# A change to a kernel

A Trainium2 kernel in raw Bass. Each change is traced through the code before it is run; then its result is given, and at the end why.

## The inputs

From the reference program:

~~~python
D_MODEL = 1024
BATCH = 1
SEQ = 256
DEPTH = 1
CHUNK = 64
Q_BLOCK = 128
MEM_LEN = 256
EPS = 1e-6
MLA_HEADS = 4
MLA_Q_RANK = 256
MLA_KV_RANK = 128
MLA_NOPE = 64
MLA_ROPE = 32
MLA_V = 128
ROPE_THETA = 10000.0
FOX_HEADS = 4
FOX_DIM = 64
CHK_HEADS = 4
CHK_DIM = 64
CHK_LEFT = 8
BAND = (CHK_LEFT + 1) * CHUNK
REL_MAX = 128
REL_SIZE = (CHUNK - 1) + REL_MAX + 1
A_WIDTH = MLA_HEADS * MLA_V
B_WIDTH = FOX_HEADS * FOX_DIM
C_WIDTH = CHK_HEADS * CHK_DIM
MIX_WIDTH = A_WIDTH + B_WIDTH + C_WIDTH
IN_SIZES = (MLA_Q_RANK, MLA_KV_RANK, MLA_ROPE,
            B_WIDTH, B_WIDTH, B_WIDTH, FOX_HEADS,
            C_WIDTH, C_WIDTH, C_WIDTH)
IN_WIDTH = sum(IN_SIZES)
IN_SPLIT_POINTS = tuple(int(v) for v in np.cumsum(IN_SIZES)[:-1])
CROSS_HEADS = 4
CROSS_DIM = 128
CROSS_WIDTH = CROSS_HEADS * CROSS_DIM
FFN_HIDDEN = ((-(-(8 * D_MODEL) // 3) + 255) // 256) * 256
DEPTH_2 = 2
N_EVEN = (DEPTH_2 + 1) // 2
N_ODD = DEPTH_2 // 2
GM_GROUPS = 4
GM_CH = D_MODEL // 8
def setup_inputs(seed=0):
    out = dict(first_inputs(seed))
    for name, value in second_inputs(seed + 1).items():
        if name != "x":
            out[name + "_2"] = value
    return out
def setup_inputs(seed=0):
    import zlib
    import numpy as np
    out = dict(_drawn_inputs(seed))
    spreads = {}
    factors = {'norm_cross': 8.0,
     'norm_mem': 6.01,
     'norm_mix_2': 5.898,
     'norm_ffn_2': 38.6,
     'ev_g_v_2': 41.723,
     'ev_b_s_2': 30.842,
     'ev_pool_scale_2': 22.169,
     'od_lam_q1_2': 64.0,
     'od_lam_k1_2': 64.0,
     'od_lam_q2_2': 131.375,
     'od_lam_k2_2': 7.397,
     'od_g_sub_2': 200.0,
     'final_norm_2': 22.5,
     'norm_ffn': 5.046}
    for name, (base, spread) in spreads.items():
        noise = np.random.default_rng([zlib.crc32(name.encode()), seed]).standard_normal(out[name].shape)
        drawn = base * np.exp(spread * noise) if base else spread * noise
        out[name] = jnp.asarray(drawn.astype(out[name].dtype))
    for name, factor in factors.items():
        out[name] = (out[name] * factor).astype(out[name].dtype)
    return out
~~~

## The kernel

This version passes the check below. Parts that the changes do not touch are left out, as marked.

~~~python
from contextlib import ExitStack
import numpy as np
import concourse.bass as bass
from concourse import mybir
P = 128
D = 1024
KT = D // P
T = 256
NB = T // P
EPS = 1e-6
NEG = -1e30
MLA_H, NOPE, ROPE, MLA_V = 4, 64, 32, 128
QK = NOPE + ROPE
FFN = 2816
FT = FFN // P
HEADS8, TOPK, NKEYS = 8, 16, 128
# ... lines 17 to 31 left out
SLOT = 4096
# ... lines 33 to 38 left out
CHOICE_TILES, GATE_TILES = 14, 12
# ... lines 40 to 43 left out
FILLERS = {("y", 0): 11, ("cross", 1): 8, ("ffn", 1): 8, ("mix_0", 0): 18, ("peer_0", 1): 10, ("sub", 0): 18, ("peer_1", 1): 10,
           "mix_1": 20, ("gu", 0): 6, ("probs", 0): 6, ("probs", 6): 6, ("probs", 8): 9, ("values", 4): 5, ("values", 6): 5, ("values", 15): 5}
COLS = {}
_at = 0
for _name, _n in (("norm_mix", 8), ("q_norm", 2), ("kv_norm", 1), ("out_norm", 8), ("norm_cross", 8),
                  ("norm_mem", 8), ("norm_ffn", 8), ("final_norm", 8), ("ada_b", 96),
                  ("norm_mix_2", 16), ("norm_ffn_2", 16), ("g_v", 4), ("pool_scale", 4), ("b_s", 4),
                  ("g_sub", 1), ("final_norm_2", 8), ("f_bias", 4)):
    COLS[_name] = (_at, _n)
    _at += _n
NCOLS = _at
def _plan():
    order = [("win", i) for i in range(5)] + [("mla",), ("ck",), ("cv",), ("wo", 0), ("wo", 1), ("wcq",), ("wco",)]
    order += [("gu", i) for i in range(FT // 2)] + [("down", i) for i in range(6)]
    order += [("ev", 0), ("ev", 1), ("ev", 2), ("evs",), ("evo", 0), ("evo", 1)] + [("pq", 0, i) for i in range(4)]
    order += [("od", i) for i in range(6)] + [("odo", 0), ("odo", 1)] + [("pq", 1, i) for i in range(4)]
# ... lines 60 to 66 stand in the diff
BLOCKS_A = 59
BUFFER = [b % 3 if b < BLOCKS_A else (b - BLOCKS_A) % 7 for b in range(ADA_BLOCKS)]
assert sum(BLOCKS_BEHIND.values()) == ADA_BLOCKS
SIZE = {("mla",): 2 * 384 + 768, ("evs",): 1024, ("down", 5): 2048}
SIZE |= {("win", i): KT * (WIN[i + 1] - WIN[i]) for i in range(5)}
# ... lines 72 to 77 left out
def program(nc, d, out):
    ctx = ExitStack()
    with ctx:
        def sb(name, n, dt=F32):
            return ctx.enter_context(nc.sbuf_tensor(name, [P, n], dt))
        sems = {}
        def sem(name):
            if name not in sems:
                sems[name] = ctx.enter_context(nc.semaphore(name))
            return sems[name]
        shared = (("HN", NB * D), ("HT", KT * T), ("ring", SLOTS * SLOT),
                  ("arena", T * NKEYS))
        with ExitStack() as whole_floats:
            hn_flat, ht_flat, ring, arena = [whole_floats.enter_context(nc.sbuf_tensor(name, [P, n], F32))[:, :] for name, n in shared]
        hn_r, ht_r, ring_r = [sb(f"{name}_rounded", n, F32R)[:, :] for name, n in shared[:3]]
# ... lines 93 to 100 stand in the diff
        cols = sb("cols", NCOLS)
        ident = sb("ident", P)[:, :]
        iota = sb("iota", P)[:, :]
        MOD = sb("MOD", 96)
        vec = sb("vec", 64)
        stat = sb("stat", 3 * 80)
        small = sb("small", 64)
        slots_t = sb("slots_t", 3 * T)[:, :].rearrange("p (a t) -> p a t", a=3)
        pos_i = sb("pos_i", NB, I32)
        ps = ctx.enter_context(nc.psum_tensor("ps", [P, 8, 512], F32))
        def col(name, i=0, n=None):
            a, w = COLS[name]
            return cols[:, a + i:a + i + (w if n is None else n)]
        class Region:
            def __init__(self, at=0):
                self.at = at
            def take(self, n, dt=None):
                a = arena[:, self.at:self.at + n]
                self.at += n
                assert self.at <= T * NKEYS, self.at
                return a if dt is None else a.bitcast(dt)
        def bc(a, n):
            return a.unsqueeze(2).to_broadcast([a.shape[0], a.shape[1], n])
        def r3(a, n):
            return a.rearrange("p (a b) -> p a b", a=n)
        w_high = r3(parts_r[:, 0:2 * SLOT], 2)
        ht_parts = [r3(parts_r[:, i * KT * T:(i + 1) * KT * T], KT) for i in (4, 5)]
        split_no = {name: i for i, name in enumerate(IN_PARTS)}
        one = Region()
        causal = r3(one.take(2 * T), NB)
        chunked = r3(one.take(2 * T), NB)
        tri = r3(one.take(2 * T), NB)
        rot = r3(one.take(2 * ROPE), NB)
        relb = one.take(2 * 4 * T).rearrange("p (b h k) -> p b h k", b=2, h=4)
        start_reuse = one.at
        pa = r3(one.take(2 * 416), NB)
        fqk = r3(one.take(4 * T), 4)
        pc = r3(one.take(2 * 260), NB)
        cqk = r3(one.take(4 * T), 4)
        pe_ = r3(one.take(2 * 256), NB)
        lat_n = r3(one.take(2 * 384), NB)
        lat_t = r3(one.take(3 * T), 3)
        mq = r3(one.take(2 * 384), NB)
        mq_t = r3(one.take(4 * T), 4)
        mkv = r3(one.take(2 * 768), NB)
# ... lines 146 to 157 stand in the diff
        ada_block = [arena[:, ada_at + i * D:ada_at + (i + 1) * D] for i in range(3)]
        c_row = arena[:, ada_at + 3 * D:ada_at + 4 * D]
        one.take(ada_at + 4 * D - one.at)
        cross_k = r3(one.take(4 * T), 4)
        cross_v = r3(one.take(2 * 512), NB)
        cross_q, cross_t = fqk, mq_t
        cross_o = r3(cqk.rearrange("p a b -> p (a b)"), NB)
        ffn = Region()
        ffn.take(2 * FT * T)
        act_high, act_low = [r3(act_parts_r[:, i * FT * T:(i + 1) * FT * T], FT) for i in range(2)]
        silu_g = r3(ffn.take(2 * 512), 2)
        diag_f = ffn.take(D)
        assert ffn.at <= parts_at
        x_rows = r3(arena[:, parts_at:parts_at + 2 * D], NB)
# ... lines 172 to 239 left out
        def norm(src, dst, segs, junk=None):
            return dict(src=src, dst=dst, segs=segs, junk=junk or dst)
        whole = [(0, D)]
        NORMS = {
# ... lines 244 to 258 left out
        at = 0
# ... lines 260 to 273 left out
        def unit_of(kind, b, g=0):
# ... lines 275 to 292 left out
            elif kind == "chk":
# ... lines 294 to 298 left out
                u["scale"], u["dv"], u["mask"] = 0.125, 64, "rel"
                u["out"] = ymix[:, b, 768:1024]
            elif kind == "cross":
                u["qk"] = [[(cross_q[:, h, b * P:(b + 1) * P], cross_k[:, h, :])] for h in range(4)]
                u["v"] = lambda kb, h: cross_v[:, kb, h * P:(h + 1) * P]
                u["scale"], u["dv"], u["mask"] = float(P) ** -0.5, 128, None
                u["out"] = cross_o[:, b, :]
            else:
# ... lines 307 to 311 left out
                u["scale"], u["dv"], u["mask"] = 0.125, 128, causal_3
# ... lines 313 to 321 left out
                sbuf, pbuf, ptbuf = (s_buf3, p_buf3, pt_buf3) if u["kind"] == "diff" else (s_buf, p_buf, pt_buf)
                u["s"], u["p"], u["pt"] = sbuf[:, n % 2], pbuf[:, n % 2], ptbuf[:, n % 2]
                n += 1
# ... lines 325 to 330 stand in the diff
        def weights_low(name):
# ... lines 332 to 338 stand in the diff
        def tile(name):
            return ps[:, tile_no[name] % 8, :]
# ... lines 341 to 360 left out
        act_l = r3(hn_r[:, 0:512], 2)
        act_h = r3(hn_r[:, 512:1024], 2)
# ... lines 363 to 373 left out
        def _(pe):
            def claim(name):
                i = len(tile_no)
                tile_no[name] = i
                if i >= 8:
                    pe.wait_ge(sem(f"drained{i % 8}"), i // 8)
                return ps[:, i % 8, :]
            def publish(ins, name):
                ins.then_inc(sem(f"filled{tile_no[name] % 8}"), 1)
                return sem(f"filled{tile_no[name] % 8}"), tile_no[name] // 8 + 1
            def in_parts(out_, w, x, first, last):
                for i, (p, q) in enumerate(((w[0], x[0]), (w[0], x[1]), (w[1], x[0]))):
                    mm = pe.matmul(out_, p, q, start=(first and i == 0), stop=(last and i == 2))
                return mm
# ... lines 388 to 397 stand in the diff
                        for k in range(KT):
# ... lines 399 to 414 stand in the diff
                    for k in range(nk):
                        if norm is not None and k % 4 == 0:
                            wait_drained(pe, (norm, b, k))
                        if ready is not None:
                            ready(b, k)
                        mm = pe.matmul(t[:, 0:n], src[:, k, b * P:(b + 1) * P], w[:, k, :],
                                       start=(k == 0), stop=(k == nk - 1))
                    released[chunk] = publish(mm, (name, b))
            def turned(chunk, name, src, w, n, norm=None):
                for i in range(n // 256):
                    t = claim((name, i))
                    for j in range(2):
                        for k in range(KT):
                            if norm is not None and i == j == k % 4 == 0:
                                for b in range(NB):
                                    wait_drained(pe, (norm, b, k))
                            mm = pe.matmul(t[:, j * T:(j + 1) * T], w[:, k, i * 256 + j * P:i * 256 + (j + 1) * P],
                                           src[:, k, :], start=(k == 0), stop=(k == KT - 1))
                    released[chunk] = publish(mm, (name, i))
            def fill(t, name):
                for _ in range(FILLERS.get(name, 0)):
                    pe.matmul(t[:, 0:P], ident, iota, start=True, stop=True)
            def turn(norm, nk=KT):
                n = NORMS[norm]
                for b in range(NB):
                    for i in range(0, nk, 4):
                        t = claim((norm, b, i))
# ... lines 442 to 463 left out
            def turn_probs(u):
                for half in range(2):
# ... lines 466 to 473 left out
                    publish(mm, ("pt", u["no"], half))
            def values(u):
                t = claim(("o", u["no"]))
# ... lines 477 to 482 left out
                publish(mm, ("o", u["no"]))
# ... lines 484 to 491 left out
            def spread(name, diag, n=8):
                pe.wait_ge(sem("diag"), SPREADS[name] + 1)
                for i in range(0, n, 4):
                    t = claim(("spread", name, i))
                    for k in range(i, i + 4):
                        mm = pe.matmul(t[:, (k - i) * P:(k - i + 1) * P], ones, diag[:, k * P:(k + 1) * P], start=True, stop=True)
                    publish(mm, ("spread", name, i))
            pe.wait_ge(sem("consts"), 48)
# ... lines 500 to 509 stand in the diff
                    turn("mem")
            wait_weights(pe, ("mla",))
            w = weights(("mla",))
            rows(("mla",), "mq", lat_t, r3(w[:, 0:768], 2), 384, 2, norm="lat")
            for half in range(2):
                for b in range(NB):
                    t = claim(("mkv", half, b))
# ... lines 517 to 529 stand in the diff
            pe.wait_ge(sem("masks"), 64)
            attention(ATT["self"])
            turn("y")
            for i in range(2):
                wait_weights(pe, ("wo", i))
                rows(("wo", i), ("wo", i), HT, r3(weights(("wo", i)), KT), 512, norm=None if i else "y")
            turn("cross")
            wait_weights(pe, ("wcq",))
            turned(("wcq",), "wcq", HT, r3(weights(("wcq",)), KT), 512, norm="cross")
            pe.wait_ge(sem("stored"), STORED["wcq"])
# ... lines 540 to 544 left out
            w = r3(weights(("wco",)), 4)
            for b in range(NB):
                for half in range(2):
                    t = claim(("wco", b, half))
                    for k in range(4):
                        mm = pe.matmul(t, cross_t[:, k, b * P:(b + 1) * P], w[:, k, half * 512:(half + 1) * 512],
                                       start=(k == 0), stop=(k == 3))
# ... lines 552 to 558 stand in the diff
                    spread("end1", diag_f)
                name = ("down", c)
                nk = 4 if c < 5 else 2
                w = parts(name, nk)
                pe.wait_ge(sem("act_ready"), (4 * c + nk) // 2)
                for k in range(nk):
                    kt = 4 * c + k
                    for b in range(NB):
                        for half in range(2):
                            mm = in_parts(down[2 * b + half], [a[:, kt, b * P:(b + 1) * P] for a in (act_high, act_low)],
                                          [p[:, k, half * 512:(half + 1) * 512] for p in w], kt == 0, kt == FT - 1)
                            if kt == FT - 1:
                                released[name] = publish(mm, ("down", b, half))
                if c < 5:
                    mm.then_inc(sem("down_read"), 1)
                    released[name] = (sem("down_read"), c + 1)
            def experts(l):
                turn(f"peer_{l}")
                def key_scores(h):
                    pe.wait_ge(sem("stored"), STORED[f"pq_{l}_{h}"])
                    t = claim((f"sc_{l}", h))
# ... lines 580 to 583 left out
                    publish(mm, (f"sc_{l}", h))
# ... lines 585 to 690 left out
            pe.wait_ge(sem("stored"), STORED["ev"])
# ... lines 692 to 718 left out
            wait_weights(pe, ("od", 0))
# ... lines 720 to 726 left out
            pe.wait_ge(sem("stored"), STORED["od"])
# ... lines 728 to 740 left out
        def _(act):
            own = [0]
            def step(ins):
                own[0] += 1
                ins.then_inc(sem("act_steps"), 1)
            def settle():
                act.wait_ge(sem("act_steps"), own[0])
            def root(name, x=None, arrived=None):
                n = NORMS[name]
                ns = len(n["segs"])
                for b in range(NB):
# ... lines 752 to 759 left out
                    for i, j, width in widths(n["segs"]):
                        ins = act.activation(rms[:, c + i:c + j], ss[:, c + i:c + j], ACT.Sqrt, bias=vec[:, 58:59] if name == "sub" else eps,
                                             scale=1.0 / width)
# ... lines 763 to 782 left out
            def stored(name):
# ... lines 784 to 786 left out
                act.sem_inc(sem("stored"), 1)
# ... lines 788 to 791 left out
            def high_part(name):
                n = split_no[name]
                wait_weights(act, name)
                if n >= 2:
                    s, v = released[IN_PARTS[n - 2]]
                    act.wait_ge(s, v)
                act.activation(weights_high(name), weights(name), ACT.Copy).then_inc(sem("weights_high"), 1)
# ... lines 799 to 817 left out
            act.wait_ge(sem("made"), 3)
            load_table(ACT.Sqrt)
            root("mix", arrived="x_loaded")
# ... lines 821 to 826 stand in the diff
            act.wait_ge(sem(f"drained{i % 8}"), i // 8 + 1)
# ... lines 828 to 847 stand in the diff
            step(act.activation(fz[:, 2], fz[:, 1], ACT.Exp))
            settle()
            act.activation(fz[:, 3], fz[:, 2], ACT.Ln, bias=unit).then_inc(sem("forget_ln"), 1)
            load_table(ACT.Exp)
            for name, dst in (("mq_t", mq_t), ("mk_t", mk_t)):
                for b in range(NB):
                    put(dst[0:QK, :, b * P:(b + 1) * P], (name, b, 0), src=lambda t: r3(t[0:QK, :], 4))
# ... lines 855 to 857 left out
            for b in range(NB):
                put(cross_v[:, b, :], ("cv", b))
            stored("cv")
# ... lines 861 to 867 left out
            high_part(("gu", 0))
            load_table(ACT.Exp)
            for i in range(2):
                put(cross_q[:, 2 * i:2 * i + 2].rearrange("p a t -> p (a t)"), ("wcq", i))
            stored("wcq")
            attention(ATT["cross"])
            load_table(ACT.Sqrt)
            for b in range(NB):
                put(cross_t[:, :, b * P:(b + 1) * P], ("cross_t", b, 0), src=lambda t: r3(t, 4))
# ... lines 877 to 879 left out
            high_part(("gu", 1))
            root("ffn", "wco")
            for i in range(FT // 2):
                if i >= 2:
                    act.wait_ge(sem("act_ready"), i - 1)
                put(silu_g[:, i % 2], (("gu", i), 0), ACT.Silu)
                t = tile_no[(("gu", i), 0)]
                act.wait_ge(sem(f"drained{t % 8}"), t // 8 + 1)
                act.sem_inc(sem("silu"), 1)
                high_part(IN_PARTS[i + 2])
            for c in range(2, 6):
                high_part(("down", c))
            load_table(ACT.Sqrt)
            end, mix = NORMS["end1"]["col"], NORMS["mix_0"]["col"]
            for b in range(NB):
                act.wait_ge(sem("x_ready"), X_READY["down"] - NB + b + 1)
# ... lines 896 to 901 left out
                act.activation(HN[:, b, :], x_rows[:, b, :], ACT.Square, accum_out=ss[:, mix + b:mix + b + 1]).then_inc(sem("end_squares"), 1)
# ... lines 903 to 906 left out
            def sub_squares(b):
                act.wait_ge(sem("y_ready"), 2 + b)
                for i, (lo, hi) in enumerate(sub["segs"]):
                    c = sub["col"] + 8 * b + i
                    step(act.activation(HN[:, b, lo:hi], do[:, b, lo:hi], ACT.Square, accum_out=ss[:, c:c + 1]))
            def sub_root(b):
                c = slice(sub["col"] + 8 * b, sub["col"] + 8 * b + 8)
                settle()
                act.activation(rms[:, c], ss[:, c], ACT.Sqrt, bias=vec[:, 58:59], scale=1.0 / P).then_inc(sem("rooted"), 1)
            def experts(l):
# ... lines 917 to 929 left out
                def keep_scores(n):
                    act.wait_ge(sem("expert_scored"), l * TILES + n + 1)
                    dst = early[:, n] if n < CHOICE_TILES else meanwhile[:, n - CHOICE_TILES]
                    act.activation(dst, ps[:, 4 + n % 2, 0:T], ACT.Gelu).then_inc(sem("early_kept"), 1)
# ... lines 934 to 950 left out
                for n in range(1, EARLY + 1):
# ... lines 952 to 955 left out
                    if SPLIT_AT <= n < SPLIT_AT + KT:
                        k = n - SPLIT_AT
                        act.activation(ht_high[:, k], HT[:, k], ACT.Copy).then_inc(sem("ht_high"), 1)
# ... lines 959 to 1024 left out
        def _(dve):
            own = [0]
            def step(ins):
                own[0] += 1
                ins.then_inc(sem("dve_steps"), 1)
# ... lines 1030 to 1057 left out
            def scale_block(name, b):
                n, ns, r = minus_two_over_rms(name, b)
                for i, (lo, hi) in enumerate(n["segs"]):
                    ins = dve.tensor_scalar(n["dst"](b)[:, lo:hi], n["src"](b)[:, lo:hi], r[:, i:i + 1], -0.5, ALU.mult, ALU.mult)
# ... lines 1062 to 1065 left out
            def scale(name, blocks=range(NB)):
                for b in blocks:
                    scale_block(name, b)
            def gain(name, dst, g, shift=None, nk=KT):
                ins = None
                for b in range(NB if shift is None else 1):
                    for i in range(0, nk, 4):
                        j = min(i + 4, nk)
                        t = wait_tile(dve, (name, b, i))
                        if shift is None:
                            part = dst[:, i:j, b * P:(b + 1) * P]
                            ins = dve.tensor_tensor(part, r3(t[:, 0:(j - i) * P], j - i), bc(g[:, i:j], P), ALU.mult)
                        else:
                            for k in range(i, j):
                                ins = dve.tensor_scalar(dst[:, k, b * P:(b + 1) * P], t[:, (k - i) * P:(k - i + 1) * P], g[:, k:k + 1],
                                                        shift[:, k:k + 1], ALU.mult, ALU.add)
                                if k < j - 1:
                                    step(ins)
                        drained(ins, (name, b, i))
# ... lines 1085 to 1101 stand in the diff
            def wait_own_tile(name):
                i = tile_no[name]
                dve.wait_ge(sem(f"drained{i % 8}"), i // 8 + 1)
            def add_to_x(tiles, row=None, norm=None):
                for n, ((b, half), name) in enumerate(tiles):
                    t = wait_tile(dve, name)
                    part = X[:, b, half * 512:(half + 1) * 512]
                    if row is None:
# ... lines 1110 to 1115 left out
                    if half == 1:
# ... lines 1117 to 1120 left out
                        if b == 0 and norm is not None:
                            scale_block(norm, 0)
            def soft(u):
                k = u["no"] % 3
                for half in range(2):
                    t = wait_tile(dve, ("s", u["no"], half))
                    dst = u["s"][:, 2 * half:2 * half + 2, :]
                    if u["mask"] is None:
                        ins = dve.tensor_scalar(dst, r3(t, 2), u["scale"], None, ALU.mult)
                    else:
# ... lines 1131 to 1134 left out
                        ins = dve.scalar_tensor_tensor(out=dst, in0=r3(t, 2), scalar=u["scale"], in1=mask, op0=ALU.mult, op1=ALU.add)
# ... lines 1136 to 1138 left out
            def weigh(u):
# ... lines 1140 to 1150 left out
                if u["kind"] in ("fox", "chk"):
                    dst = u["out"].rearrange("p (a b n) -> p b a n", a=2, b=2)
                    src = t[:, 0:n].rearrange("p (b a n) -> p b a n", a=2, b=2)
                    w = w.rearrange("p (b a) -> p b a", b=2).unsqueeze(3).to_broadcast([P, 2, 2, u["dv"]])
                else:
                    dst = r3(u["out"] if u["kind"] != "diff" else dtmp[:, k, :], 4)
                    src, w = r3(t[:, 0:n], 4), bc(w, u["dv"])
                drained(dve.tensor_tensor(dst, src, w, ALU.mult), ("o", u["no"]))
# ... lines 1159 to 1174 left out
            def modulation(n):
                for b in range(ada_done[0], ada_done[0] + n):
# ... lines 1177 to 1180 left out
                    dve.tensor_tensor_reduce(out=x, in0=x, in1=c_row, scale=1.0, scalar=0.0, op0=ALU.mult, op1=ALU.add,
                                             accum_out=MOD[:, b:b + 1]).then_inc(sem("ada_block_read"), 1)
                ada_done[0] += n
            def add_ada_bias(l):
                dve.wait_ge(sem("ada_block_read"), (48, ADA_BLOCKS)[l])
                part = MOD[:, 48 * l:48 * l + 48]
                step(dve.tensor_tensor(part, part, col("ada_b", 48 * l, 48), ALU.add))
# ... lines 1188 to 1192 left out
            def diagonal(name, dst, v, n=8, factor=1.0):
                settle()
                dve.scalar_tensor_tensor(out=r3(dst[:, 0:n * P], n), in0=ident.unsqueeze(1).to_broadcast([P, n, P]), scalar=factor,
                                         in1=bc(v, P), op0=ALU.mult, op1=ALU.mult).then_inc(sem("diag"), 1)
            def rotate(dst1, dst2, x1, x2, c, s, tmp):
# ... lines 1198 to 1201 left out
                step(dve.tensor_tensor(dst1, tmp[0], tmp[1], ALU.subtract))
                step(dve.tensor_tensor(dst2, tmp[2], tmp[3], ALU.add))
            dve.memset(ones, 1.0).then_inc(sem("made"), 1)
            dve.memset(eps, EPS).then_inc(sem("made"), 1)
            dve.memset(unit, 1.0).then_inc(sem("made"), 1)
# ... lines 1207 to 1220 stand in the diff
            step(dve.tensor_scalar(fz[:, 2], fz[:, 0], -1.0, None, ALU.mult))
            settle()
# ... lines 1223 to 1228 stand in the diff
                c = rot[:, b, 0:16].unsqueeze(1).to_broadcast([P, 4, 16])
                s = rot[:, b, 16:32].unsqueeze(1).to_broadcast([P, 4, 16])
                tmp = [r3(rtmp[:, i, :], 4) for i in range(4)]
# ... lines 1232 to 1243 left out
            step(dve.scalar_tensor_tensor(out=fz[:, 1], in0=fz[:, 0], scalar=0.0, in1=fz[:, 3], op0=ALU.min, op1=ALU.subtract))
# ... lines 1245 to 1252 left out
            scale("y")
            gain("y", HT, col("out_norm"))
            add_to_x([((b, i), (("wo", i), b)) for i in range(2) for b in range(NB)], norm="cross")
            scale("cross", [1])
            gain("cross", HT, col("norm_cross"))
            modulation(3)
            low_part(("gu", 0))
# ... lines 1260 to 1263 left out
            low_part(("gu", 1))
            modulation(2)
            add_to_x([((b, half), ("wco", b, half)) for b in range(NB) for half in range(2)], norm="ffn")
            scale("ffn", [1])
            gain("ffn", HT, col("norm_ffn"))
            split_ht()
            for i in range(FT // 2):
                dve.wait_ge(sem("silu"), i + 1)
                t = wait_tile(dve, (("gu", i), 1))
                drained(dve.tensor_tensor(act_f[:, i % 2], r3(silu_g[:, i % 2], 2), r3(t, 2), ALU.mult), (("gu", i), 1))
                wait_own_tile((("gu", i), 1))
                pair = slice(2 * i, 2 * i + 2)
                step(dve.tensor_copy(act_high[:, pair], act_f[:, i % 2]))
                settle()
                dve.tensor_tensor(act_low[:, pair], act_f[:, i % 2], act_high[:, pair].bitcast(F32), ALU.subtract).then_inc(sem("act_ready"), 1)
                modulation(1)
                low_part(IN_PARTS[i + 2])
                modulation(2)
            diagonal("end1", diag_f, col("final_norm"))
            for c in range(5):
                modulation(2)
                if c + 2 < 6:
                    low_part(("down", c + 2))
                modulation(1)
            add_ada_bias(0)
            end, mix = NORMS["end1"]["col"], NORMS["mix_0"]["col"]
            def end_add(b):
                for half in range(2):
                    t = wait_tile(dve, ("down", b, half))
                    part = X[:, b, half * 512:(half + 1) * 512]
                    drained(dve.tensor_tensor(part, part, t, ALU.add), ("down", b, half))
                wait_own_tile(("down", b, 0))
                wait_own_tile(("down", b, 1))
                dve.sem_inc(sem("x_ready"), 1)
            def end_times_row(b):
                for half in range(2):
                    c = slice(half * 512, (half + 1) * 512)
                    t = wait_tile(dve, ("spread", "end1", 4 * half))
                    ins = dve.tensor_tensor(x_rows[:, b, c], X[:, b, c], t, ALU.mult)
# ... lines 1303 to 1349 left out
            def experts(l):
# ... lines 1351 to 1371 left out
                for i in range(4):
                    m = slice(4 * i, 4 * i + 4)
                    for h in (2 * i, 2 * i + 1):
                        dve.wait_ge(sem("stored"), STORED[f"sc_{l}_{h}"])
# ... lines 1376 to 1464 left out
                def u_arrived(n, turn=None):
                    count = 16 * (l * LATE // E_SLOTS + (n - EARLY) // E_SLOTS + 1)
                    dve.wait_ge(sem(f"expert_u{n % E_SLOTS}_arrived"), count if turn is None else turn * (16 * STEP // E_SLOTS) + count)
                def v_arrived(n, turn=None):
                    count = 16 * (l * len(range(n % E_SLOTS, TILES, E_SLOTS)) + n // E_SLOTS + 1)
                    dve.wait_ge(sem(f"expert_v{n % E_SLOTS}_arrived"), count if turn is None else turn * (16 * STEP // E_SLOTS) + count)
# ... lines 1471 to 1588 left out
            dve.wait_ge(sem("stored"), STORED["vg"])
# ... lines 1590 to 1607 left out
            dve.wait_ge(sem("stored"), STORED["ev"])
# ... lines 1609 to 1620 left out
            for g in range(0, 4, 2):
                t = wait_tile(dve, ("mixed", g))
                drained(dve.tensor_tensor(HT[:, 4 + g:6 + g, :], r3(t, 2), bc(col("pool_scale", g, 2), T), ALU.mult), ("mixed", g))
            wait_own_tile(("mixed", 2))
            dve.sem_inc(sem("h_ready"), 1)
            modulation(14)
            add_ada_bias(1)
            dve.wait_ge(sem("stored"), STORED["g1_0"])
# ... lines 1629 to 1682 left out
            for a in range(2):
                dve.wait_ge(sem("stored"), STORED[f"od{2 * a + 1}"])
# ... lines 1685 to 1707 left out
            dve.wait_ge(sem("stored"), STORED["g1_1"])
# ... lines 1709 to 1716 left out
            def step(ins):
                own[0] += 1
                ins.then_inc(sem("pool_steps"), 1)
# ... lines 1720 to 1750 left out
        def _(sp):
            for b in range(NB):
                sp.dma_start(X[:, b, :], d["x"][:, b * D:(b + 1) * D]).then_inc(sem(f"x_loaded{b}"), 16)
            sp.dma_start(cols[:, :], d["cols"]).then_inc(sem("consts"), 16)
            sp.dma_start(ident, d["perm"][:, 0:P]).then_inc(sem("consts"), 16)
            sp.dma_start(iota, d["perm"][:, P:2 * P]).then_inc(sem("consts"), 16)
            def load(i):
                name = STREAM[i]
                if i >= SLOTS:
                    s, v = released[STREAM[i - SLOTS]]
                    sp.wait_ge(s, v)
                sp.dma_start(weights(name), d["stream"][i, :, 0:SIZE.get(name, SLOT)]).then_inc(sem(f"arrived{i % SLOTS}"), 16)
            def load_experts(l):
# ... lines 1764 to 1766 left out
                def fetch_early(n):
                    if n >= P_SLOTS:
                        sp.wait_ge(sem("expert_scored"), base + n - P_SLOTS + 1)
                    sp.dma_start(pre_u[:, n % P_SLOTS], u[n]).then_inc(sem(f"early_u{n % P_SLOTS}_arrived"), 16)
                def fetch_u(s, src, free=None):
                    if free is not None:
                        sp.wait_ge(sem("expert_scored"), free)
                    sp.dma_start(exp_u[:, s, :], src).then_inc(sem(f"expert_u{s}_arrived"), 16)
                def fetch_v(s, src, free=None, split=None):
                    if split is not None:
                        sp.wait_ge(sem("expert_v"), split)
                    if free is not None:
                        sp.wait_ge(sem("expert_used"), free)
                    sp.dma_start(exp_v[:, s, :], src).then_inc(sem(f"expert_v{s}_arrived"), 16)
                def chunk_read(i):
                    s, v = released[("pq", l, i)]
                    sp.wait_ge(s, v)
# ... lines 1784 to 1795 left out
                for n in range(E_SLOTS, EARLY):
# ... lines 1797 to 1800 left out
                    if n in U_AT:
                        j = EARLY + U_AT.index(n)
                        sp.wait_ge(sem("early_read"), l + 1)
# ... lines 1804 to 1818 left out
                sp.wait_ge(sem("expert_used"), (l + 1) * (TILES + 1))
            def load_keys(l):
                sp.dma_start(keys_t.rearrange("p s n -> p (s n)"), d["keys"][l]).then_inc(sem("keys_loaded"), 16)
            load(0)
            sp.dma_start(mem.rearrange("p b n -> p (b n)"), d["mem"]).then_inc(sem("mem_loaded"), 16)
            load(1)
            sp.dma_start(arena[:, 0:3 * 2 * T], d["masks"]).then_inc(sem("masks"), 16)
            sp.dma_start(rot.rearrange("p b n -> p (b n)"), d["rot"]).then_inc(sem("masks"), 16)
            sp.dma_start(relb.rearrange("p b h k -> p (b h k)"), d["rel"]).then_inc(sem("masks"), 16)
            sp.dma_start(pos_i[:, :], d["pos"]).then_inc(sem("masks"), 16)
            fetched = [0]
            def fetch_block():
                b = fetched[0]
                if b == 0:
                    sp.wait_ge(sem("stored"), STORED["cv"])
                if BUFFER[b] in BUFFER[:b]:
                    sp.wait_ge(sem("ada_block_read"), max(a for a in range(b) if BUFFER[a] == BUFFER[b]) + 1)
                sp.dma_start(ada_block[BUFFER[b]], d["ada"][b]).then_inc(sem(f"ada_block{BUFFER[b]}_arrived"), 16)
                fetched[0] += 1
            for i in range(2, len(STREAM)):
                name = STREAM[i]
                if name == ("evs",):
                    sp.wait_ge(sem("x_ready"), X_READY["end1"])
                    sp.dma_start(pool_mat.rearrange("p s g t -> p (s g t)"), d["pool"]).then_inc(sem("pool_mat"), 16)
                    sp.dma_start(tri_2, d["masks"][:, 4 * T:4 * T + P]).then_inc(sem("pool_mat"), 16)
                if name == ("evs",):
                    for _ in range(BLOCKS_BEHIND[("pool",)]):
                        fetch_block()
                    load_keys(0)
# ... lines 1848 to 1855 stand in the diff
                    fetch_block()
                if name in (("pq", 0, 3), ("pq", 1, 3)):
                    load_experts(name[1])
                if name == ("pq", 0, 3):
                    sp.dma_start(causal_3.rearrange("p b k -> p (b k)"), d["masks"][:, 0:2 * T]).then_inc(sem("consts3"), 16)
                    sp.dma_start(inv_f, d["inv_f"]).then_inc(sem("consts3"), 16)
                    sp.dma_start(lam_in.rearrange("p a n -> p (a n)"), d["lam"]).then_inc(sem("consts3"), 16)
            for b in range(NB):
                sp.wait_ge(sem("x_ready"), X_READY["end2"] - NB + b + 1)
                sp.dma_start(out[0, b * P:(b + 1) * P, :], HN[:, b, :]).then_inc(sem("written"), 16)
            sp.wait_ge(sem("written"), 16 * NB)
H_READY = {n: i + 1 for i, n in enumerate(("mix", "lat", "mem", "y", "cross", "ffn", "mix_0", "even_y", "peer_0", "mix_1", "sub", "peer_1"))}
X_READY = {n: NB * (i + 1) for i, n in enumerate(("wo", "wco", "down", "end1", "mix_0", "peer_0", "mix_1", "peer_1", "end2"))}
def head_stores(l):
    return [f"pq_{l}_0", f"sc_{l}_0", f"pq_{l}_1"] + [n for h in range(2, HEADS8) for n in (f"pq_{l}_{h}", f"sc_{l}_{h - 1}")] + [f"sc_{l}_{HEADS8 - 1}"]
STORED = {n: i + 1 for i, n in enumerate(("pc", "win", "mla", "cv", "wcq", "vg", "ev", "g1_0", *head_stores(0),
                                          "od1", "od3", "od", "g1_1", *head_stores(1)))}
SPREADS = {n: i for i, n in enumerate(("end1", "b_s", "g1_0", "g2_0", "g1_1", "g2_1", "end2"))}
def _tiles(w):
    k, n = w.shape
    return w.reshape(k // P, P, n).transpose(1, 0, 2).reshape(P, -1)
def _layout(a):
    f = np.float32
    m = {k: np.asarray(v) for k, v in a.items()}
    stream = np.zeros((len(STREAM), P, SLOT), f)
    w_in, ckv, gu, down = m["w_in"][0], m["w_ckv"][0], m["w_gu"][0], m["w_down"][0]
    ev, od = m["ev_w_in_2"][0], m["od_w_in_2"][0]
# ... lines 1883 to 1917 left out
    def cv(x):
        return np.asarray(x).reshape(-1, P).T
    parts = {"norm_mix": cv(m["norm_mix"]), "q_norm": cv(m["q_norm"]), "kv_norm": cv(m["kv_norm"]), "out_norm": cv(m["out_norm"]),
# ... lines 1921 to 1925 left out
    cols = np.zeros((P, NCOLS), f)
# ... lines 1927 to 1968 left out
~~~

## The check

Each version is built for the chip and then run in the instruction-level simulator with its race detector on. The run must end, and the outputs must be finite and agree with the reference within bounds. A version can fail by a data race, a semaphore race, a deadlock, NaN or inf, wrong values, a read of memory that it has not written, or a refusal by the build. The simulator fills memory that was never written with NaN and refuses most reads of bytes that still belong to an earlier tile.

## Change 1, to the kernel above

~~~diff
--- before.py
+++ after.py
@@ -60,7 +60,8 @@
     return order
 STREAM = _plan()
 WIN = (0, 416, 928, 1188, 1700, 1956)
-IN_PARTS = [("gu", i) for i in range(FT // 2)] + [("down", i) for i in range(6)] + [("od", i) for i in range(1, 6)]
+START_PARTS = [("win", i) for i in range(1, 5)] + [("ck",), ("cv",)]
+IN_PARTS = START_PARTS + [("gu", i) for i in range(FT // 2)] + [("down", i) for i in range(6)] + [("od", i) for i in range(1, 6)]
 ADA_BLOCKS = 96
 BLOCKS_BEHIND = {("wcq",): 3, ("gu", 0): 6, ("gu", 1): 5, ("ev", 0): 3, ("ev", 1): 3, ("pool",): 11, ("evs",): 9, ("evo", 1): 14}
 BLOCKS_BEHIND |= {name: 3 for name in [("gu", i) for i in range(3, 11)] + [("down", i) for i in range(6)]}
@@ -93,8 +94,7 @@
         parts_at = 13600
         act_parts_r = sb("act_parts", 2 * FT * T, F32R)[:, :]
         sb("arena_before", parts_at - 2 * FT * T)
-        parts_r = sb("parts", 3 * SLOT, F32R)[:, :]
-        sb("arena_behind", T * NKEYS - parts_at - 3 * SLOT)
+        parts_r = sb("parts", T * NKEYS - parts_at, F32R)[:, :]
         HN = hn_flat.rearrange("p (b n) -> p b n", b=NB)
         HT = ht_flat.rearrange("p (k t) -> p k t", k=KT)
         X = sb("X", NB * D)[:, :].rearrange("p (b n) -> p b n", b=NB)
@@ -146,12 +146,15 @@
         mk = r3(one.take(2 * 384), NB)
         mk_t = r3(one.take(4 * T), 4)
         rtmp = r3(one.take(4 * 64), 4)
+        start_ht = [r3(a, KT) for a in (hn_r, parts_r[:, one.at - parts_at:one.at - parts_at + KT * T])]
         flb = one.take(2 * 4 * T).rearrange("p (b h k) -> p b h k", b=2, h=4)
         nfl = one.take(2 * 4 * P).rearrange("p (b h k) -> p b h k", b=2, h=4)
+        start_high = r3(parts_r[:, one.at - parts_at:one.at - parts_at + 2 * SLOT], 2)
         ymix = r3(one.take(2 * D), NB)
         s_buf = one.take(2 * D).rearrange("p (u m k) -> p u m k", u=2, m=4)
         p_buf = one.take(2 * D).rearrange("p (u m k) -> p u m k", u=2, m=4)
         pt_buf = one.take(2 * D).rearrange("p (u m a q) -> p u m a q", u=2, m=4, a=2)
+        mem_parts = [r3(parts_r[:, one.at - parts_at + i * KT * T:one.at - parts_at + (i + 1) * KT * T], KT) for i in (1, 0)]
         mem_t = r3(one.take(KT * T), KT)
         mem = r3(one.take(2 * D), NB)
         ada_at = parts_at + 3 * SLOT
@@ -325,6 +328,7 @@
         tile_no = {}
         chunk_no = {name: i for i, name in enumerate(STREAM)}
         released = {}
+        HT_PARTS = {"mix": 4, "mem": 8, "ffn": 12, "od": 16}
         def weights(name):
             s = chunk_no[name] % SLOTS
             return ring[:, s * SLOT:s * SLOT + SIZE.get(name, SLOT)]
@@ -332,7 +336,8 @@
             s = chunk_no[name] % SLOTS
             return ring_r[:, s * SLOT:s * SLOT + SIZE.get(name, SLOT)]
         def weights_high(name):
-            return w_high[:, split_no[name] % 2, 0:SIZE.get(name, SLOT)]
+            buffers = start_high if name in START_PARTS else w_high
+            return buffers[:, split_no[name] % 2, 0:SIZE.get(name, SLOT)]
         def wait_weights(eng, name):
             i = chunk_no[name]
             eng.wait_ge(sem(f"arrived{i % SLOTS}"), 16 * (i // SLOTS + 1))
@@ -388,10 +393,11 @@
             def parts(name, nk=KT):
                 pe.wait_ge(sem("weights_low"), split_no[name] + 1)
                 return r3(weights_high(name), nk), r3(weights_low(name), nk)
-            def turned_in_parts(name, ht_ready=None):
+            def turned_in_parts(name, ht_ready=None, x=ht_parts, to=None):
                 w = parts(name)
+                to = name if to is None else to
                 for i in range(2):
-                    t = claim((name, i))
+                    t = claim((to, i))
                     if i == 0:
                         fill(t, name)
                     for j in range(2):
@@ -399,16 +405,18 @@
                             if ht_ready is not None and i == j == k % 2 == 0:
                                 pe.wait_ge(sem("ht_parts"), ht_ready + k // 2 + 1)
                             c = slice(i * 256 + j * P, i * 256 + (j + 1) * P)
-                            mm = in_parts(t[:, j * T:(j + 1) * T], [p[:, k, c] for p in w], [h[:, k, :] for h in ht_parts], k == 0, k == KT - 1)
-                    released[name] = publish(mm, (name, i))
-            def rows_in_parts(name):
-                pe.wait_ge(sem("ht_parts"), 8)
+                            mm = in_parts(t[:, j * T:(j + 1) * T], [p[:, k, c] for p in w], [h[:, k, :] for h in x], k == 0, k == KT - 1)
+                    released[name] = publish(mm, (to, i))
+            def rows_in_parts(name, ht_ready=HT_PARTS["od"], x=ht_parts, to=None):
+                pe.wait_ge(sem("ht_parts"), ht_ready)
                 w = parts(name)
+                to = name if to is None else to
+                n = w[0].shape[2]
                 for b in range(NB):
-                    t = claim((name, b))
+                    t = claim((to, b))
                     for k in range(KT):
-                        mm = in_parts(t, [h[:, k, b * P:(b + 1) * P] for h in ht_parts], [p[:, k, :] for p in w], k == 0, k == KT - 1)
-                    released[name] = publish(mm, (name, b))
+                        mm = in_parts(t[:, 0:n], [h[:, k, b * P:(b + 1) * P] for h in x], [p[:, k, :] for p in w], k == 0, k == KT - 1)
+                    released[name] = publish(mm, (to, b))
             def rows(chunk, name, src, w, n, nk=KT, norm=None, ready=None):
                 for b in range(NB):
                     t = claim((name, b))
@@ -500,10 +508,14 @@
             pe.wait_ge(sem("made"), 3)
             turn("mix")
             for i in range(5):
-                wait_weights(pe, ("win", i))
-                n = WIN[i + 1] - WIN[i]
-                w = r3(weights(("win", i)), KT)
-                (turned if i in (1, 3) else rows)(("win", i), ("win", i), HT, w, n, norm=None if i else "mix")
+                name = ("win", i)
+                if i == 0:
+                    wait_weights(pe, name)
+                    rows(name, name, HT, r3(weights(name), KT), WIN[1], norm="mix")
+                elif i in (1, 3):
+                    turned_in_parts(name, 0 if i == 1 else None, start_ht)
+                else:
+                    rows_in_parts(name, HT_PARTS["mix"], start_ht)
                 if i == 1:
                     turn("lat", 3)
                 if i == 2:
@@ -517,13 +529,12 @@
                     mm = pe.matmul(t[:, 0:384], lat_t[:, 2, b * P:(b + 1) * P], w[:, 768 + half * 384:768 + (half + 1) * 384],
                                    start=True, stop=True)
                     released[("mla",)] = publish(mm, ("mkv", half, b))
-            wait_weights(pe, ("ck",))
-            turned(("ck",), "ck", mem_t, r3(weights(("ck",)), KT), 512, norm="mem")
+            pe.wait_ge(sem("ht_parts"), HT_PARTS["mem"])
+            turned_in_parts(("ck",), None, mem_parts, "ck")
             pe.wait_ge(sem("roped"), 1)
             turn_heads("mq_t", mq, QK, 4)
             turn_heads("mk_t", mk, QK, 4)
-            wait_weights(pe, ("cv",))
-            rows(("cv",), "cv", mem_t, r3(weights(("cv",)), KT), 512)
+            rows_in_parts(("cv",), HT_PARTS["mem"], mem_parts, "cv")
             pe.wait_ge(sem("heads_turned"), 4)
             pe.wait_ge(sem("stored"), STORED["win"])
             pe.wait_ge(sem("forget"), 1)
@@ -552,7 +563,7 @@
                     released[("wco",)] = publish(mm, ("wco", b, half))
             turn("ffn")
             for i in range(FT // 2):
-                turned_in_parts(("gu", i), ht_ready=0 if i == 0 else None)
+                turned_in_parts(("gu", i), ht_ready=HT_PARTS["ffn"] - 4 if i == 0 else None)
             down = [claim(("down", b, half)) for b in range(NB) for half in range(2)]
             for c in range(6):
                 if c == 5:
@@ -821,6 +832,8 @@
             act.wait_ge(sem("mem_loaded"), 16)
             root("mem")
             act.wait_ge(sem("consts"), 48)
+            high_part(("win", 1))
+            high_part(("win", 2))
             for b in range(NB):
                 put(pa[:, b, :], (("win", 0), b), src=lambda t: t[:, 0:416])
             i = tile_no[(("win", 0), 1)]
@@ -828,20 +841,24 @@
             root("lat")
             for i in range(2):
                 put(fqk[:, 2 * i:2 * i + 2].rearrange("p a t -> p (a t)"), (("win", 1), i))
+            high_part(("win", 3))
             for b in range(NB):
                 put(pc[:, b, :], (("win", 2), b), src=lambda t: t[:, 0:260])
             stored("pc")
+            high_part(("win", 4))
             for i in range(2):
                 put(cqk[:, 2 * i:2 * i + 2].rearrange("p a t -> p (a t)"), (("win", 3), i))
             for b in range(NB):
                 put(pe_[:, b, :], (("win", 4), b), src=lambda t: t[:, 0:256])
             stored("win")
+            high_part(("ck",))
             for b in range(NB):
                 put(mq[:, b, :], ("mq", b), src=lambda t: t[:, 0:384])
             for half in range(2):
                 for b in range(NB):
                     put(mkv[:, b, half * 384:(half + 1) * 384], ("mkv", half, b), src=lambda t: t[:, 0:384])
             stored("mla")
+            high_part(("cv",))
             for i in range(2):
                 put(cross_k[:, 2 * i:2 * i + 2].rearrange("p a t -> p (a t)"), ("ck", i))
             act.wait_ge(sem("forget_in"), 1)
@@ -1085,17 +1102,17 @@
                 wait_own_tile((name, b, i))
                 settle()
                 dve.sem_inc(sem("h_ready"), 1)
-            def split_ht():
+            def split_ht(src=HT, dst=ht_parts):
                 quarter = [slice(2 * q, 2 * q + 2) for q in range(4)]
-                step(dve.tensor_copy(ht_parts[0][:, quarter[0]], HT[:, quarter[0]]))
+                step(dve.tensor_copy(dst[0][:, quarter[0]], src[:, quarter[0]]))
                 for q in range(4):
                     if q < 3:
-                        step(dve.tensor_copy(ht_parts[0][:, quarter[q + 1]], HT[:, quarter[q + 1]]))
+                        step(dve.tensor_copy(dst[0][:, quarter[q + 1]], src[:, quarter[q + 1]]))
                         settle(1)
                     else:
                         settle()
                     k = quarter[q]
-                    dve.tensor_tensor(ht_parts[1][:, k], HT[:, k], ht_parts[0][:, k].bitcast(F32), ALU.subtract).then_inc(sem("ht_parts"), 1)
+                    dve.tensor_tensor(dst[1][:, k], src[:, k], dst[0][:, k].bitcast(F32), ALU.subtract).then_inc(sem("ht_parts"), 1)
             def low_part(name):
                 dve.wait_ge(sem("weights_high"), split_no[name] + 1)
                 dve.tensor_tensor(weights_low(name), weights(name), weights_high(name).bitcast(F32), ALU.subtract).then_inc(sem("weights_low"), 1)
@@ -1207,14 +1224,20 @@
             dve.wait_ge(sem("consts"), 48)
             scale("mix")
             gain("mix", HT, col("norm_mix"))
+            split_ht(HT, start_ht)
+            scale("mem")
+            low_part(("win", 1))
+            low_part(("win", 2))
+            scale("lat")
+            lat_g = cols[:, COLS["q_norm"][0]:COLS["q_norm"][0] + 3]
+            gain("lat", lat_t, lat_g, nk=3)
+            low_part(("win", 3))
+            gain("mem", mem_t, col("norm_mem"))
+            low_part(("win", 4))
+            split_ht(mem_t, mem_parts)
             dve.wait_ge(sem("masks"), 64)
             for h in range(4):
                 step(dve.tensor_tensor(relb[:, :, h, :], relb[:, :, h, :], chunked, ALU.add))
-            scale("mem")
-            scale("lat")
-            lat_g = cols[:, COLS["q_norm"][0]:COLS["q_norm"][0] + 3]
-            gain("lat", lat_t, lat_g, nk=3)
-            gain("mem", mem_t, col("norm_mem"))
             dve.wait_ge(sem("stored"), STORED["pc"])
             step(dve.tensor_tensor(fz[:, 0], pc[:, :, 256:260], col("f_bias").unsqueeze(1).to_broadcast([P, NB, 4]), ALU.add))
             settle()
@@ -1223,6 +1246,8 @@
             step(dve.tensor_tensor(fz[:, 1], fz[:, 0], fz[:, 2], ALU.min))
             settle()
             dve.sem_inc(sem("forget_in"), 1)
+            low_part(("ck",))
+            low_part(("cv",))
             dve.wait_ge(sem("stored"), STORED["mla"])
             for b in range(NB):
                 q = mq[:, b, :].rearrange("p (h n) -> p h n", h=4)
@@ -1848,8 +1873,8 @@
                 if name == ("od", SLOTS):
                     sp.wait_ge(sem("x_ready"), X_READY["peer_0"])
                     load_keys(1)
-                if name == ("ck",):
-                    sp.wait_ge(sem("h_ready"), H_READY["mem"])
+                if name == ("wcq",):
+                    sp.wait_ge(sem("stored"), STORED["cv"])
                     sp.dma_start(c_row, d["c_row"]).then_inc(sem("c_loaded"), 16)
                 load(i)
                 for _ in range(BLOCKS_BEHIND.get(name, 0)):
~~~

### Trace

1. Hunks in the diff's order.
- `IN_PARTS` gains six leading names, `START_PARTS`, so its positions and `split_no` shift by 6.
- `parts_r` grows to the arena's end, replacing the filler `arena_behind`.
- New views: `start_ht` (over `hn_r` and the `flb` area), `start_high` (over `ymix` to `pt_buf`), `mem_parts` (over `mem` and `mem_t`).
- `HT_PARTS` counts; `weights_high` picks a buffer pair by name.
- PE: `turned_in_parts` and `rows_in_parts` take `x` and `to`; win 1-4, ck and cv use them; `("gu", 0)` waits with base 8.
- ACT: six new `high_part` calls. DVE: `split_ht(src, dst)`, two new splits, six `low_part` calls, `scale`/`gain` moved ahead of the masks.
- SP: the `c_row` load moves from ck to wcq and waits for `STORED["cv"]`.

2. Addresses, in words of a partition. `start_reuse` is 512·3+64+2048 = 3648. Adding 832, 1024, 520, 1024, 512, 768, 768, 768, 1024, 1536, 768, 1024 and 256 gives `one.at` 14472. `start_ht` low is then 14472-16520, exactly `flb`. `start_high` is 17544-25736. `mem_parts[1]` is 25736-27784 (= `mem_t`) and `mem_parts[0]` is 27784-29832 (= `mem`). The arena ends at 32768, so each slice is inside `parts_r`. `arena_behind` plus the old `parts_r` is the same total, so space is unchanged.

3. Does `start_ht[0]` overwrite HN while PE still turns it? `gain("mix", ...)` waits for all turned tiles before `split_ht(HT, start_ht)`, so those reads are done. The `mem` norm's destination and junk are in lines left out and no guess is made.

4. Does `split_ht(mem_t, mem_parts)` destroy its source? The high part goes into `mem`, already turned when `gain("mem", ...)` ended. The low part is written element for element over `mem_t`, after the copy of that quarter has settled. This closes.

5. Counts of `ht_parts`: four increments per split give mix 4, mem 8, ffn 12. PE waits 1..4 for win 1, 4 for win 2, 8 for ck and cv, and 9..12 for `("gu", 0)` through base `HT_PARTS["ffn"] - 4`. These agree.

6. Start order, with the ring. The shared buffers plus X and the arena leave room for three slots of 4096 words; `SLOTS` itself is left out, and three is the most that fits in about 208 KiB. Chunks: win 0-4 are 0-4, mla 5, ck 6, cv 7, wo 8-9, wcq 10, wco 11, `("gu", 0)` 12. ACT does `high_part` for win 1, win 2, win 3, win 4, ck, cv; DVE does `low_part` in the same order, giving `weights_high` and `weights_low` 1..6. win 3 arrives after `released` of win 0, win 4 after win 1, ck after win 3, cv after win 4. Each release but that of win 0, which has no split, follows a matmul whose split is earlier on both ACT and DVE. No cycle appears.

7. `c_row` at 28960-29984 overlaps `mem_parts[0]`. The load waits for `STORED["cv"]`, which ACT reaches only after the cv tiles; PE's reads are done. `fetch_block` at `b == 0` has the same wait. This closes.

8. Who else uses positions in `IN_PARTS`? In `high_part`, `released[IN_PARTS[n - 2]]` uses `split_no`, which shifts consistently. But the ACT ffn loop, in no hunk, has `high_part(IN_PARTS[i + 2])`, and the DVE loop has `low_part(IN_PARTS[i + 2])`. Before the change, i=0 named `("gu", 2)` and i=10 named `("down", 1)`. Now the list starts win 1, win 2, win 3, win 4, ck, cv, gu 0. So i=0 names `("win", 3)`, i=3 names `("cv",)`, i=4 names `("gu", 0)` and i=10 names `("gu", 6)`. Parts gu 2 to gu 10, down 0 and down 1 are never split.

9. Does that stop the run? Before the loop `weights_high` and `weights_low` are 8 (six plus gu 0 and gu 1). Each trip still adds one. PE's `parts(("gu", 2))` waits `split_no + 1` = 9 and is let through by the split of win 3. At the end the count is 19; `("down", 0)` waits 18 and `("down", 1)` 19; the explicit `high_part(("down", c))` for c = 2..5 adds the rest, and down 2 waits for `released` of down 0, which PE reaches. No hang follows from the counts.

10. What does trip i=0 touch? `high_part(("win", 3))` waits for an arrival of chunk 3 and for `released[("win", 1)]`, both long past. It reads slot 0 (chunk 3 % 3) and writes `start_high[:, 0]`, words 17544-21640, 4096 words. `w_high` begins at 13600, so `w_high[:, 1]` is 17696-21792. `("gu", 1)` has `split_no` 7, so its high part lies there, and PE reads it for its matmuls.
 ACT has only waited for the `("gu", 0)` first tile to be drained. PE goes on through gu 0's second tile to gu 1 with nothing from this ACT instruction awaited: gu 1 needs `weights_low` 8, already given. The ACT write and the PE reads of 17696-21640 have no order between them.

11. Slot 0 as well: it holds `("gu", 0)` (chunk 12 % 3 = 0). SP loads chunk 15 there once `released[("gu", 0)]` fires. ACT's read under the name win 3 waits for none of that, and no release of that slot waits for ACT. DVE's `low_part(("win", 3))` then writes slot 0 in place; its wait is `weights_high` 3, already met. DVE has waited for gu 0's second tile, so PE's reads of gu 0 are done, but the DMA of gu 3 into the slot is started by that same fill and is unordered with the DVE write.

12. Could the result merely be wrong? PE's gu 2 would use stale `w_high[:, 0]` and an unsplit slot, so values would be wrong too, without even awaiting the arrival of gu 2. The race detector is on, however, and the unordered overlaps are met in the first trips of the ffn loop, before any output is written.

13. Weighing: the start section closes where it can be traced. The shifted `IN_PARTS[i + 2]` in both ffn loops is certain on every schedule. It keeps the semaphore counts intact, so no deadlock hides it, and gives unordered ACT/PE access to 17696-21640 and DVE/DMA access to slot 0. The forecast is a data race, with wrong values behind it.

Verdict before the run: it fails with a data race (chance of passing: 3 in 100).

### Result

The version failed with a data race.

~~~text
RaceCondition: Single-core race (core 0)
WRITE(parts) without proper synchronization with prior op READ(parts) which is PE instruction #964, but this WRITE is only synchronized with PE instructions through #941.
Prior Instruction I-1184 :  PE Matmult out=[dt.float32@ps_set+1536:[[4096, 128], [1, 256]]] in=[dt.float32r@parts_set+12032:[[19168, 128], [1, 256]], dt.float32r@parts_set+3840:[[19168, 128], [1, 128]]] start_tensor_calc=False stop_tensor_calc=False tile_size=(128, 128) tile_position=(0, 0) 
Current Instruction I-7334 : ACT Activation wait:S[filled7]>=1 out=[dt.float32r@parts_set+3944:[[19168, 128], [1, 4096]]] in=[dt.float32@ring_set:[[12288, 128], [1, 4096]], 0, 1, 0] func=ActivationFunctionType.Copy  update:S[weights_high]++1
~~~

## Trying a fix

Steps 8 and 10 found it. The write I-7334, `parts_set+3944`, is win 3's high part in `start_high`; the prior read, PE #964 at 3840, is `("gu", 0)` in `w_high[:, 0]`. Synchronization reaches only #941. Both `IN_PARTS[i + 2]` lines must skip `START_PARTS`.

~~~diff
--- before.py
+++ after.py
@@ -904,5 +904,5 @@
                 act.wait_ge(sem(f"drained{t % 8}"), t // 8 + 1)
                 act.sem_inc(sem("silu"), 1)
-                high_part(IN_PARTS[i + 2])
+                high_part(IN_PARTS[len(START_PARTS) + i + 2])
             for c in range(2, 6):
                 high_part(("down", c))
@@ -1303,5 +1303,5 @@
                 dve.tensor_tensor(act_low[:, pair], act_f[:, i % 2], act_high[:, pair].bitcast(F32), ALU.subtract).then_inc(sem("act_ready"), 1)
                 modulation(1)
-                low_part(IN_PARTS[i + 2])
+                low_part(IN_PARTS[len(START_PARTS) + i + 2])
                 modulation(2)
             diagonal("end1", diag_f, col("final_norm"))
~~~

Trips 0 to 10 again name gu 2 to gu 10, down 0 and down 1, whose `split_no` values 8 to 18 follow the eight earlier splits. Each then waits for its own arrival and for the last reader of its buffer. Counts and space stay as they were. The remaining risk is the left-out od code: an index into `IN_PARTS` or a literal `ht_parts` count there would now be stale and was hidden by this race. Chance of passing: 82 in 100.

The patched version passed the check.

The run confirms the cause: both loops split their own parts again, the race is gone and no second fault shows, so the left-out od code raised none either (the patched version was not run on a chip). The patch cures the fault. It restores the intended waits, adds no others and gives up no part of the change. The two hunks ran together, so neither is proven alone.

## Why change 1 failed

A buffer may be overwritten only after its last reader. That rule comes from the code's own `released[IN_PARTS[n - 2]]` wait. It protected these lines while `i + 2` picked the part whose buffer the trip was to refill.

A chip would meet the fault too: the engines run independently, as the Trainium skill's big-picture page states, and by the code PE would also multiply `("gu", 2)` with parts not made for it (not run).

The trace in hindsight. Steps 8 and 10 decided it. Step 8 is false in "Parts gu 2 to gu 10, down 0 and down 1 are never split": trips 6 to 10 name gu 2 to gu 6, too late, so only gu 7 to gu 10, down 0 and down 1 are never named. Step 10 found the instruction and its missing wait but paired it with gu 1 at 17696-21640; the message reports the tail of gu 0's buffer, of which the write covers 17544-17696. The gu 1 overlap and step 11's slot 0 overlap were not reported by a run of their own; the patched version has neither.

Steps 3 and 4 rested on left-out `NORMS` lines, and step 6 inferred three slots. The message's 12288-word ring settles the slots; the pass settles the rest for the simulator only.

To carry over. When names are put in front of a list, check every use that indexes it by a bare number, including loops in no hunk, and work out which buffer and which release wait each trip then picks.
